# A change to a kernel

A Trainium2 kernel in Tile for eight cores. Each change is traced through the code before it is run; then its result is given, and at the end why.

## The inputs

From the reference program:

~~~python
D_MODEL = 2048
BATCH = 1
SEQ = 512
DEPTH = 1
DA_HEADS = 4
DA_QK_DIM = 64
DA_V_DIM = 128
Q_BLOCK = 128
HG_HEADS = 6
HG_K_DIM = 128
HG_V_DIM = 128
HG_CHUNK = 16
NSA_HEADS = 6
NSA_KV_HEADS = 2
NSA_GROUP = NSA_HEADS // NSA_KV_HEADS
NSA_DIM = 128
CMP_LEN = 32
CMP_STRIDE = 16
CMP_HIDDEN = 256
SLC_BLOCK = 64
SLC_TOPK = 16
SLC_Q_BLOCK = 64
WINDOW = 512
WIN_Q_BLOCK = 128
FORCE_BONUS = 1.0e4
D_A = DA_HEADS * DA_V_DIM
D_B = HG_HEADS * HG_V_DIM
D_C = NSA_HEADS * NSA_DIM
D_MIX = D_A + D_B + D_C
D_FF = ((8 * D_MODEL // 3 + 255) // 256) * 256
IN_SIZES = (
    DA_HEADS * 2 * DA_QK_DIM, DA_HEADS * 2 * DA_QK_DIM, D_A,
    HG_HEADS * HG_K_DIM, HG_HEADS * HG_K_DIM, D_B, D_B,
    D_C,
    NSA_KV_HEADS * NSA_DIM, NSA_KV_HEADS * NSA_DIM,
    NSA_KV_HEADS * NSA_DIM, NSA_KV_HEADS * NSA_DIM,
    NSA_KV_HEADS * NSA_DIM, NSA_KV_HEADS * NSA_DIM,
    NSA_HEADS * 3,
)
D_IN = sum(IN_SIZES)
kernel_name = "hymba_diffattn_hgrn2_nsa_trunk"
~~~

The reference program's inputs, by name, type and shape, before any split over the cores:

~~~text
x: bfloat16 [1, 512, 2048]
attn_norm: bfloat16 [1, 2048]
w_in: bfloat16 [1, 2048, 6930]
da_lam_q1: bfloat16 [1, 64]
da_lam_k1: bfloat16 [1, 64]
da_lam_q2: bfloat16 [1, 64]
da_lam_k2: bfloat16 [1, 64]
da_norm: bfloat16 [1, 4, 128]
hg_gamma: bfloat16 [1, 768]
hg_norm: bfloat16 [1, 6, 128]
nsa_pe_k: bfloat16 [1, 32, 128]
nsa_pe_v: bfloat16 [1, 32, 128]
nsa_ck_w1: bfloat16 [1, 4096, 256]
nsa_ck_w2: bfloat16 [1, 256, 128]
nsa_cv_w1: bfloat16 [1, 4096, 256]
nsa_cv_w2: bfloat16 [1, 256, 128]
w_out: bfloat16 [1, 2048, 2048]
ffn_norm: bfloat16 [1, 2048]
w_gate: bfloat16 [1, 2048, 5632]
w_up: bfloat16 [1, 2048, 5632]
w_down: bfloat16 [1, 5632, 2048]
final_norm: bfloat16 [2048]
~~~

## The kernel

This version passes the check below.

~~~python
import numpy as np
import ml_dtypes
from concourse import mybir
import concourse.bass as bass
ALU = mybir.AluOpType
ACT = mybir.ActivationFunctionType
AX = mybir.AxisListType
BF = mybir.dt.bfloat16
F32 = mybir.dt.float32
U8 = mybir.dt.uint8
RG = [list(range(8))]
ALL = ("core_a", "core_b", "hbm")
NEG = -1.0e30
EPS = 1e-6
def input_shard_spec():
    return {
        "nsa_pe_k": (None, ALL, None),
        "nsa_pe_v": (None, ALL, None),
        "nsa_ck_w1": (None, ALL, None),
        "nsa_cv_w1": (None, ALL, None),
        "w_out": (None, None, ALL),
        "ffn_norm": (None, ALL),
        "w_gate": (None, None, ALL),
        "w_up": (None, None, ALL),
        "w_down": (None, ALL, None),
    }
def _constants():
    i = np.arange(128)
    u, t = i[:, None], i[None, :]
    c = {}
    lev = []
    lmask = [(u == t)]
    for l in range(7):
        same = (u >> l) == (t >> l)
        right = ((t >> l) & 1) == 1
        lev.append(same & np.where(right, u <= t, u > t))
        lmask.append(((u >> (l + 1)) == (t >> (l + 1))) & (((u >> l) & 1) == 0) & right)
    incl, suff = (u <= t), (u > t)
    same_tok = (u % 16) == (t % 16)
    c["cb"] = np.concatenate(
        [np.eye(128), np.ones((128, 128))] + lev + [incl, suff, same_tok], axis=1
    ).astype(ml_dtypes.bfloat16)
    c["lm"] = np.stack(lmask, 1).reshape(128, 1024).astype(np.uint8)
    pm = np.zeros((8, 128, 512 + 64 + 64), np.float32)
    pf = np.zeros((8, 128, 8), np.float32)
    for core in range(8):
        p, br = core % 2, (core // 2) % 2
        for s, blk in enumerate((p, 3 - p)):
            q = blk * 128 + i
            k0 = 0 if s == 0 else 256
            keys = k0 + np.arange(256)
            pm[core, :, 256 * s:256 * s + 256] = np.where(keys[None, :] <= q[:, None], 0, NEG)
            ends = np.arange(32) * 16 + 31
            ok = ends[None, :] <= q[:, None]
            ok[:, 31] = False
            pm[core, :, 512 + 32 * s:544 + 32 * s] = np.where(ok, 0, NEG)
            pm[core, :, 576 + 32 * s:608 + 32 * s] = ok
            pf[core, :, s] = np.where(q < 511, 0.0, 1e30) if br else 1e30
            pf[core, :, 2 + s] = (511 - q) if br else 0
        pf[core, :, 4] = 1 - br
        pf[core, :, 5] = br
    c["pm"] = pm.astype(ml_dtypes.bfloat16)
    c["pf"] = pf
    return c
def kernel(tc, ins, outs):
    nc = tc.nc
    V, S, T, G = nc.vector, nc.scalar, nc.tensor, nc.gpsimd
    out = outs[0]
    C = _constants()
    d_cb = nc.inline_tensor(C["cb"], name="c_cb")
    d_lm = nc.inline_tensor(C["lm"], name="c_lm")
    d_pm = nc.inline_tensor(C["pm"], name="c_pm")
    d_pf = nc.inline_tensor(C["pf"], name="c_pf")
    pid = nc.sync.partition_id()
    pv = nc.vector.partition_id()
    par = nc.sync.snap(pid % 2)
    hh = nc.sync.snap(pid % 6)
    aa = nc.sync.snap(pid // 2)
    gg = nc.sync.snap(pid // 4)
    jb = nc.sync.snap((pid // 2) % 2)
    from contextlib import ExitStack
    es = ExitStack()
    with tc.block(schedule_with_timeline_sim=True), es:
        cp = es.enter_context(tc.sbuf_pool(name="const", bufs=1))
        wk = es.enter_context(tc.sbuf_pool(name="work", bufs=1))
        ld = nc.sync.dma_start
        def lda(out_, in_, after):
            first = out_[0:1]
            last = after[0:1]
            while len(first.shape) > 2:
                first = first[:, 0]
            while len(last.shape) > 2:
                last = last[:, 0]
            ld(out=first[:, 0:1], in_=last[:, 0:1])
            ld(out=out_, in_=in_)
        def gather(dst, src):
            with tc.collective(replica_groups=RG, shared_outs=[dst], sems=1) as cc:
                (recv,) = cc.sems
                inc = cc.remote_dma_broadcast_einops(dst, src, remote_sem=recv, repeat="R p f -> S p R f")
                cc.wait_inc(recv, inc, acquire=[dst])
        def gather2(*pairs):
            with tc.collective(replica_groups=RG, shared_outs=[d for d, _ in pairs], sems=len(pairs)) as cc:
                incs = [cc.remote_dma_broadcast_einops(d, sr, remote_sem=sem, repeat="R p f -> S p R f") for (d, sr), sem in zip(pairs, cc.sems)]
                for (d, _), sem, inc in zip(pairs, cc.sems, incs):
                    cc.wait_inc(sem, inc, acquire=[d])
        xb = wk.tile([128, 4, 2048], BF, name="xb", tag="X")
        cb = cp.tile([128, 128 * 12], BF, name="cb")
        ld(out=cb[:, 0:128], in_=d_cb[:, 0:128])
        gat = cp.tile([16, 128], BF, name="gat")
        ld(out=gat[:], in_=ins["attn_norm"][0].rearrange("(k p) -> k p", p=128))
        xv = ins["x"][0].rearrange("(b p) c -> p b c", p=128)
        for c0, c1 in ((0, 256), (256, 512), (512, 1024), (1024, 1536), (1536, 2048)):
            ld(out=xb[:, :, c0:c1], in_=xv[:, :, c0:c1])
        ident = cb[:, 0:128]
        ones = cb[:, 128:256]
        lev = cb[:, 256:256 + 896]
        incl = cb[:, 1152:1280]
        suff = cb[:, 1280:1408]
        samet = cb[:, 1408:1536]
        wi = ins["w_in"][0].rearrange("(k p) c -> p k c", p=128)
        wp = es.enter_context(tc.sbuf_pool(name="wp", bufs=1, side="right"))
        w_a = wp.tile([128, 16, 530], BF, name="w_a", tag="SA")
        w_c = wp.tile([128, 16, 512], BF, name="w_c", tag="SB")
        w_q = wp.tile([128, 16, 512], BF, name="w_q", tag="SC")
        w_v = wp.tile([128, 16, 256], BF, name="w_v", tag="SD")
        ld(out=w_a[:, :, 0:128], in_=wi[:, :, bass.ds(hh * 128 + 1536, 128)])
        ld(out=w_a[:, :, 128:146], in_=wi[:, :, 6912:6930])
        ld(out=w_a[:, :, 274:402], in_=wi[:, :, bass.ds(aa * 128 + par * 512 + 512, 128)])
        ld(out=w_a[:, :, 402:530], in_=wi[:, :, bass.ds(jb * 512 + gg * 128 + par * 256 + 5888, 128)])
        ld(out=w_a[:, :, 146:274], in_=wi[:, :, bass.ds(hh * 128 + 2304, 128)])
        ld(out=cb[:, 128:], in_=d_cb[:, 128:])
        w1 = cp.tile([128, 2, 4, 256], BF, name="w1")
        pe4 = cp.tile([4, 2, 128], BF, name="pe4")
        for n, (a, pe) in enumerate((("nsa_ck_w1", "nsa_pe_k"), ("nsa_cv_w1", "nsa_pe_v"))):
            ld(out=w1[:, n], in_=ins[a][0].rearrange("(l p) c -> p l c", p=128))
            ld(out=pe4[:, n], in_=ins[pe][0])
        pm = cp.tile([128, 640], BF, name="pm")
        ld(out=pm[:], in_=d_pm[bass.ds(pid, 1)].rearrange("o p c -> (o p) c"))
        pf = cp.tile([128, 8], F32, name="pf")
        ld(out=pf[:], in_=d_pf[bass.ds(pid, 1)].rearrange("o p c -> (o p) c"))
        lamv = cp.tile([128, 4, 64], BF, name="lamv")
        for n, a in enumerate(("da_lam_q1", "da_lam_k1", "da_lam_q2", "da_lam_k2")):
            ld(out=lamv[:, n, :], in_=ins[a][0:1, :].to_broadcast([128, 64]))
        dan = cp.tile([128, 1], BF, name="dan")
        ld(out=dan[:], in_=ins["da_norm"][0, bass.ds(aa, 1), :].rearrange("o p -> p o"))
        ld(out=w_c[:], in_=wi[:, :, 5376:5888])
        ld(out=w_q[:, :, 0:128], in_=wi[:, :, bass.ds(aa * 128, 128)])
        lda(w_q[:, :, 128:512], wi[:, :, bass.ds(gg * 384 + 4608, 384)], w_q[:, :, 0:128])
        lm = cp.tile([128, 8, 128], U8, name="lm")
        ld(out=lm[:], in_=d_lm[:, :].rearrange("p (l t) -> p l t", l=8))
        wgs, wus, wdr = ins["w_gate"][0], ins["w_up"][0], ins["w_down"][0]
        chain = []
        def ldc(out_, in_):
            lda(out_, in_, chain[-3])
            chain.append(out_)
        epsT = cp.tile([128, 1], F32, name="epsT")
        V.memset(epsT[:], EPS)
        mhalf = cp.tile([128, 4], F32, name="mhalf")
        G.memset(mhalf[:], -0.5)
        S.preload_act_table_set("natural_log_exp_and_others")
        onesf = cp.tile([128, 128], F32, name="onesf")
        V.memset(onesf[:], 1.0)
        identf = cp.tile([128, 128], F32, name="identf")
        V.tensor_copy(out=identf[:], in_=ident)
        sametf = cp.tile([128, 128], F32, name="sametf")
        V.tensor_copy(out=sametf[:], in_=samet)
        pp = es.enter_context(tc.psum_pool(name="pp", bufs=2))
        r = wk.tile([128, 4], F32, name="r")
        ssq = wk.tile([128, 4], F32, name="ssq")
        junk = wk.tile([128, 2048], BF, name="junk", tag="JC")
        junk2 = wk.tile([128, 2048], BF, name="junk2", tag="J")
        def rsqrt_mean(dst, src, n, rows=128):
            S.activation(out=dst, in_=src, func=ACT.Ln, bias=epsT[0:rows], scale=1.0 / n)
            S.activation(out=dst, in_=dst, func=ACT.Exp, scale=-0.5)
        hT = wk.tile([128, 16, 512], BF, name="hT", tag="hT")
        gatf = wk.tile([128, 16], F32, name="gatf")
        pga = pp.tile([128, 16], BF, name="pga", tag="tr", bufs=1)
        T.transpose(pga[:], gat[:], ident[0:16, 0:16])
        V.tensor_copy(out=gatf[:], in_=pga[:])
        for k in range(16):
            pt = pp.tile([128, 4, 128], BF, name="pt", tag="w", bufs=4)
            for b in range(4):
                T.transpose(pt[:, b, :], xb[:, b, 128 * k:128 * k + 128], ident)
            if k % 2 == 0:
                V.tensor_scalar(out=hT[:, k, :], in0=pt[:].rearrange("p b t -> p (b t)"), scalar1=gatf[:, k:k + 1], scalar2=None, op0=ALU.mult)
            else:
                S.activation(out=hT[:, k, :], in_=pt[:].rearrange("p b t -> p (b t)"), func=ACT.Copy, scale=gatf[:, k:k + 1])
        for b in range(4):
            if b % 2 == 0:
                S.activation(out=junk[:], in_=xb[:, b, :], func=ACT.Square, accum_out=ssq[:, b:b + 1])
            else:
                V.scalar_tensor_tensor(out=junk2[:], in0=xb[:, b, :], scalar=1.0, in1=xb[:, b, :], op0=ALU.mult, op1=ALU.mult, accum_out=ssq[:, b:b + 1])
        rsqrt_mean(r[:], ssq[:], 2048)
        f = wk.tile([128, 4, 128], F32, name="f", tag="f")
        gts = wk.tile([128, 4, 18], F32, name="gts")
        for b in range(4):
            ps = pp.tile([128, 146], F32, name="psf", tag="pj")
            for k in range(16):
                T.matmul(ps[:], lhsT=hT[:, k, 128 * b:128 * b + 128], rhs=w_a[:, k, 0:146], start=k == 0, stop=k == 15)
            V.tensor_scalar(out=f[:, b, :], in0=ps[:, 0:128], scalar1=r[:, b:b + 1], scalar2=None, op0=ALU.mult)
            S.activation(out=gts[:, b, :], in_=ps[:, 128:146], func=ACT.Copy, scale=r[:, b:b + 1])
        prb = pp.tile([128, 512], F32, name="prb", tag="pj")
        for b in range(4):
            dg = wk.tile([128, 128], F32, name="dg", tag="dg", bufs=2)
            V.tensor_scalar(out=dg[:], in0=identf[:], scalar1=r[:, b:b + 1], scalar2=None, op0=ALU.mult)
            T.matmul(prb[:, 128 * b:128 * b + 128], lhsT=onesf[:], rhs=dg[:], start=True, stop=True)
        rbc = wk.tile([128, 512], F32, name="rbc")
        S.copy(out=rbc[:], in_=prb[:])
        ysend = cp.tile([128, 768], BF, name="ysend")
        ysn = cp.tile([128, 768], BF, name="ysn")
        fa = wk.tile([128, 4, 128], F32, name="fa", tag="fa")
        fl = wk.tile([128, 4, 128], F32, name="fl", tag="fl")
        lf = wk.tile([128, 4, 128], F32, name="lf", tag="lf")
        lhi = wk.tile([128, 4, 128], BF, name="lhi", tag="lhi")
        llo = wk.tile([128, 4, 128], BF, name="llo", tag="llo")
        key = wk.tile([128, 4, 128], BF, name="key", tag="key")
        V.scalar_tensor_tensor(out=fa[:], in0=f[:], scalar=-1.0, in1=f[:], op0=ALU.mult, op1=ALU.max)
        S.activation(out=fl[:], in_=fa[:], func=ACT.Exp, scale=-1.0)
        S.activation(out=fl[:], in_=fl[:], func=ACT.Ln, bias=1.0)
        V.scalar_tensor_tensor(out=lf[:], in0=f[:], scalar=0.0, in1=fl[:], op0=ALU.min, op1=ALU.subtract)
        V.tensor_copy(out=lhi[:], in_=lf[:])
        V.tensor_tensor(out=llo[:], in0=lf[:], in1=lhi[:], op=ALU.subtract)
        V.tensor_tensor(out=fa[:], in0=lf[:], in1=f[:], op=ALU.subtract)
        S.activation(out=key[:], in_=fa[:], func=ACT.Exp)
        qhg = wk.tile([128, 512], BF, name="qhg")
        qda = wk.tile([128, 2, 256], BF, name="qda")
        qns = wk.tile([128, 3, 256], BF, name="qns")
        G.memset(qda[:], 0.0)
        def proj_d(dst, wt, col, quse):
            n = 256 if quse else 512
            ps = pp.tile([128, n], F32, name="psd", tag="pj")
            src = hTq if quse else hT
            for k in range(16):
                T.matmul(ps[:], lhsT=wt[:, k, col:col + 128], rhs=src[:, k, :], start=k == 0, stop=k == 15)
            V.tensor_tensor(out=dst, in0=ps[:], in1=(rbq if quse else rbc)[:], op=ALU.mult)
        xs = wk.tile([128, 2, 512], BF, name="xs", tag="xs")
        xr = wk.tile([128, 2, 8, 512], BF, name="xr", tag="X")
        for n in range(2):
            proj_d(xs[:, n], w_a, 274 + 128 * n, False)
        gather2((xr[:, 0], xs[:, 0]), (xr[:, 1], xs[:, 1]))
        proj_d(qhg[:], w_a, 146, False)
        kT = wk.tile([128, 512], BF, name="kT")
        pk = pp.tile([128, 4, 128], BF, name="pk", tag="tr", bufs=1)
        for b in range(4):
            T.transpose(pk[:, b, :], key[:, b, :], ident)
        S.copy(out=kT[:], in_=pk[:].rearrange("p b t -> p (b t)"))
        lda(w_v[:, :, 0:128], wi[:, :, bass.ds(hh * 128 + 3072, 128)], w_q[:, :, 0:128])
        w2 = cp.tile([128, 2, 2, 128], BF, name="w2")
        for n, a in enumerate(("nsa_ck_w2", "nsa_cv_w2")):
            ld(out=w2[:, n], in_=ins[a][0].rearrange("(l p) c -> p l c", p=128))
        lda(w_v[:, :, 128:256], wi[:, :, bass.ds(hh * 128 + 3840, 128)], w_q[:, :, 0:128])
        hgn = cp.tile([128, 1], BF, name="hgn")
        ld(out=hgn[:], in_=ins["hg_norm"][0, bass.ds(hh, 1), :].rearrange("o p -> p o"))
        wo = cp.tile([128, 16, 256], BF, name="wo", tag="wo")
        lda(wo[:], ins["w_out"][0].rearrange("(k p) c -> p k c", p=128), w_v[:, :, 0:128])
        pq = pv % 2
        hTq = wk.tile([128, 16, 256], BF, name="hTq", tag="hTq")
        rbq = wk.tile([128, 256], F32, name="rbq", tag="rbq")
        hTc = wk.tile([128, 16, 32, 4], BF, name="hTc", tag="JC")
        rbcc = wk.tile([128, 32, 4], F32, name="rbcc")
        cof = (pv % 4) * 4
        V.tensor_copy(out=hTc[:], in_=hT[:].rearrange("p k (m i) -> p k m i", i=16)[:, :, :, bass.ds(cof, 4)])
        V.tensor_copy(out=rbcc[:], in_=rbc[:].rearrange("p (m i) -> p m i", i=16)[:, :, bass.ds(cof, 4)])
        for s, blk in enumerate((pq, 3 - pq)):
            V.tensor_copy(out=hTq[:, :, 128 * s:128 * s + 128], in_=hT[:, :, bass.ds(blk * 128, 128)])
            V.tensor_copy(out=rbq[:, 128 * s:128 * s + 128], in_=rbc[:, bass.ds(blk * 128, 128)])
        gq = wk.tile([128, 2, 9], F32, name="gq")
        gv4 = gts[:].rearrange("p b (g c) -> p b g c", g=2)
        for s, blk in enumerate((pq, 3 - pq)):
            V.tensor_copy(out=gq[:, s:s + 1, :], in_=gv4[:, bass.ds(blk, 1), bass.ds(pv // 4, 1), :].rearrange("p b g c -> p (b g) c"))
        peT = cp.tile([128, 2, 4], BF, name="peT")
        ppe = pp.tile([128, 2, 4], BF, name="ppe", tag="tr", bufs=1)
        for n in range(2):
            T.transpose(ppe[:, n], pe4[:, n], ident[0:4, 0:4])
        V.tensor_copy(out=peT[:], in_=ppe[:])
        selc = wk.tile([128, 2, 2, 32, 4], BF, name="selc")
        for n in range(2):
            for g in range(2):
                ps = pp.tile([128, 32, 4], F32, name="psc", tag="pj")
                for k in range(16):
                    T.matmul(ps[:].rearrange("p m i -> p (m i)"), lhsT=w_c[:, k, 256 * n + 128 * g:256 * n + 128 * g + 128], rhs=hTc[:, k].rearrange("p m i -> p (m i)"), start=k == 0, stop=k == 15)
                tmp = wk.tile([128, 32, 4], F32, name="tmpc", tag="tmpc", bufs=2)
                V.tensor_tensor(out=tmp[:], in0=ps[:], in1=rbcc[:], op=ALU.mult)
                V.tensor_tensor(out=selc[:, n, g], in0=tmp[:], in1=peT[:, n:n + 1, :].to_broadcast([128, 32, 4]), op=ALU.add)
        hidp = wk.tile([128, 2, 2, 64], BF, name="hidp")
        for n in range(2):
            ps = pp.tile([128, 2, 64], F32, name="psh", tag="pj")
            for h2 in range(2):
                for i in range(4):
                    T.matmul(ps[:, h2, :].rearrange("p (g m) -> p g m", g=2), lhsT=w1[:, n, i, 128 * h2:128 * h2 + 128], rhs=selc[:, n, :, :, i], start=i == 0, stop=i == 3)
            V.tensor_copy(out=hidp[:, n], in_=ps[:])
        hidr = wk.tile([128, 8, 256], BF, name="hidr", tag="J")
        gather(hidr[:], hidp[:].rearrange("p a b c -> p (a b c)"))
        E = wk.tile([128, 9, 512], BF, name="E", tag="E")
        for b in range(4):
            for half in range(2):
                ps = pp.tile([128, 4, 128], F32, name="pse", tag="w", bufs=4)
                for n, lx in enumerate((lhi, llo)):
                    if half == 0:
                        T.matmul(ps[:].rearrange("p l t -> p (l t)"), lhsT=lx[:, b, :], rhs=lev[:, 0:512], start=n == 0, stop=n == 1)
                    else:
                        T.matmul(ps[:, 0:3].rearrange("p l t -> p (l t)"), lhsT=lx[:, b, :], rhs=lev[:, 512:896], start=n == 0, stop=n == 1)
                for n, lx in enumerate((lhi, llo)):
                    if half == 1:
                        T.matmul(ps[:, 3], lhsT=lx[:, b, :], rhs=incl if b % 2 else suff, start=n == 0, stop=n == 1)
                S.activation(out=E[:, 4 * half:4 * half + 4, 128 * b:128 * b + 128], in_=ps[:], func=ACT.Exp)
        ps9 = pp.tile([128, 4, 128], F32, name="ps9", tag="w", bufs=4)
        for b in range(4):
            terms = [(b, incl if b >= 2 else suff)]
            if b == 3:
                terms.append((2, ones))
            if b == 0:
                terms.append((1, ones))
            seq = [(lx, bb, m) for (bb, m) in terms for lx in (lhi, llo)]
            for n, (lx, bb, m) in enumerate(seq):
                T.matmul(ps9[:, b], lhsT=lx[:, bb, :], rhs=m, start=n == 0, stop=n == len(seq) - 1)
        S.activation(out=E[:, 8, :], in_=ps9[:].rearrange("p b t -> p (b t)"), func=ACT.Exp)
        ps = pp.tile([128, 256], F32, name="psd", tag="pj")
        for k in range(16):
            T.matmul(ps[:], lhsT=w_q[:, k, 0:128], rhs=hTq[:, k, :], start=k == 0, stop=k == 15)
        for c in range(2):
            sl = slice(64 * c, 64 * c + 64)
            V.tensor_tensor(out=qda[sl, c], in0=ps[sl], in1=rbq[sl], op=ALU.mult)
        kx = wk.tile([128, 2, 512], BF, name="kx")
        vx = wk.tile([128, 512], BF, name="vx", tag="vx")
        tv = wk.tile([128, 2, 4, 128], BF, name="tv")
        pe2 = (pv // 2) * 2
        def take_kv(n):
            V.tensor_copy(out=kx[:, n:n + 1], in_=xr[:, n, bass.ds(pe2, 1), :])
            V.tensor_copy(out=vx[:].unsqueeze(1), in_=xr[:, n, bass.ds(pe2 + 1, 1), :])
            pk = pp.tile([128, 4, 128], BF, name="pkv", tag="tr", bufs=1)
            for b in range(4):
                T.transpose(pk[:, b], vx[:, 128 * b:128 * b + 128], ident)
            S.copy(out=tv[:, n], in_=pk[:])
        def attend(qT, n, scale, win):
            kTt = kx[:, n]
            sa = pp.tile([128, 256], F32, name="sa", tag="w", bufs=4)
            sb = pp.tile([128, 512], F32, name="sb", tag="w", bufs=4)
            T.matmul(sa[:], lhsT=qT[:, 0:128], rhs=kTt[:, 0:256], start=True, stop=False)
            T.matmul(sa[:], lhsT=ident, rhs=pm[:, 0:256], start=False, stop=True)
            T.matmul(sb[:, 0:256], lhsT=qT[:, 128:256], rhs=kTt[:, 0:256], start=True, stop=True)
            T.matmul(sb[:, 256:512], lhsT=qT[:, 128:256], rhs=kTt[:, 256:512], start=True, stop=False)
            T.matmul(sb[:, 256:512], lhsT=ident, rhs=pm[:, 256:512], start=False, stop=True)
            nm = wk.tile([128, 2], F32, name="nm", tag="nm", bufs=3)
            V.tensor_reduce(out=nm[:, 0:1], in_=sa[:], axis=AX.X, op=ALU.max, negate=True)
            V.tensor_reduce(out=nm[:, 1:2], in_=sb[:], axis=AX.X, op=ALU.max, negate=True)
            if win:
                V.scalar_tensor_tensor(out=nm[:], in0=nm[:], scalar=scale, in1=pf[:, 0:2], op0=ALU.mult, op1=ALU.min)
            else:
                V.tensor_scalar(out=nm[:], in0=nm[:], scalar1=scale, scalar2=None, op0=ALU.mult)
            P = wk.tile([128, 768], BF, name="P", tag="P", bufs=2)
            rs = wk.tile([128, 2], F32, name="rs", tag="rs", bufs=3)
            S.activation(out=P[:, 0:256], in_=sa[:], func=ACT.Exp, scale=scale, bias=nm[:, 0:1], accum_out=rs[:, 0:1])
            S.activation(out=P[:, 256:768], in_=sb[:], func=ACT.Exp, scale=scale, bias=nm[:, 1:2], accum_out=rs[:, 1:2])
            ptp = pp.tile([128, 6, 128], BF, name="ptp", tag="w", bufs=4)
            for c in range(6):
                T.transpose(ptp[:, c], P[:, 128 * c:128 * c + 128], ident)
            pT = wk.tile([128, 6, 128], BF, name="pT", tag="pT", bufs=2)
            (S.copy if win else V.tensor_copy)(out=pT[:], in_=ptp[:])
            o = pp.tile([128, 2, 128], F32, name="o", tag="o", bufs=1)
            for c in range(2):
                T.matmul(o[:, 0], lhsT=pT[:, c], rhs=tv[:, n, c], start=c == 0, stop=c == 1)
            for c in range(4):
                T.matmul(o[:, 1], lhsT=pT[:, 2 + c], rhs=tv[:, n, c], start=c == 0, stop=c == 3)
            return o, rs, nm
        lp = wk.tile([128, 2, 64], F32, name="lp")
        lv4 = lamv[:].rearrange("p (a two) d -> p a two d", two=2)
        V.tensor_tensor(out=lp[:], in0=lv4[:, :, 0], in1=lv4[:, :, 1], op=ALU.mult)
        ls = wk.tile([128, 2], F32, name="ls")
        V.tensor_reduce(out=ls[:], in_=lp[:], axis=AX.X, op=ALU.add)
        S.activation(out=ls[:], in_=ls[:], func=ACT.Exp)
        nlam = wk.tile([128, 1], F32, name="nlam")
        V.tensor_tensor(out=nlam[:], in0=ls[:, 1:2], in1=ls[:, 0:1], op=ALU.subtract)
        V.tensor_scalar(out=nlam[:], in0=nlam[:], scalar1=-0.2, scalar2=None, op0=ALU.add)
        dang = wk.tile([128, 1], F32, name="dang")
        V.tensor_scalar(out=dang[:], in0=dan[:], scalar1=0.8, scalar2=None, op0=ALU.mult)
        ol = wk.tile([128, 2, 2], F32, name="ol")
        od = wk.tile([128, 2, 128], F32, name="od")
        dss = wk.tile([128, 2], F32, name="dss")
        ya = wk.tile([128, 2, 128], BF, name="ya")
        take_kv(0)
        take_kv(1)
        o0, rs0, _ = attend(qda[:, 0], 0, 0.125, False)
        V.reciprocal(out=ol[:, 0], in_=rs0[:])
        for s in range(2):
            V.tensor_scalar(out=od[:, s], in0=o0[:, s], scalar1=ol[:, 0, s:s + 1], scalar2=None, op0=ALU.mult)
        pg = pp.tile([128, 8, 31], F32, name="pg", tag="tr", bufs=1)
        hv = hidr[:].rearrange("p r (x m) -> p r x m", m=32)
        for rr in range(8):
            of = 0 if rr < 4 else 1
            T.matmul(pg[:], lhsT=ident, rhs=hv[:, rr, :, of:of + 31], start=rr == 0, stop=rr == 7)
        hx = wk.tile([128, 4, 31], F32, name="hx")
        V.tensor_copy(out=hx[:], in_=pg[:].rearrange("p (x g) m -> p x g m", g=2)[:, :, bass.ds(pv // 4, 1), :].rearrange("p x g m -> p (x g) m"))
        h3 = wk.tile([128, 4, 31], F32, name="h3")
        V.tensor_tensor(out=h3[:], in0=hx[:], in1=hx[:], op=ALU.mult)
        V.tensor_scalar(out=h3[:], in0=h3[:], scalar1=0.044715, scalar2=1.0, op0=ALU.mult, op1=ALU.add)
        V.tensor_tensor(out=h3[:], in0=h3[:], in1=hx[:], op=ALU.mult)
        V.tensor_scalar(out=h3[:], in0=h3[:], scalar1=-25.0, scalar2=None, op0=ALU.max)
        S.activation(out=h3[:], in_=h3[:], func=ACT.Exp, scale=-2.0 * 0.7978845608028654)
        S.activation(out=h3[:], in_=h3[:], func=ACT.Ln, bias=1.0)
        S.activation(out=h3[:], in_=h3[:], func=ACT.Exp, scale=-1.0)
        gl = wk.tile([128, 4, 31], BF, name="gl")
        V.tensor_tensor(out=gl[:], in0=hx[:], in1=h3[:], op=ALU.mult)
        pkc = pp.tile([128, 32], F32, name="pkc", tag="tr", bufs=1)
        for h2 in range(2):
            T.matmul(pkc[:, 0:31], lhsT=w2[:, 0, h2], rhs=gl[:, h2], start=h2 == 0, stop=h2 == 1)
        kcT = wk.tile([128, 31], BF, name="kcT")
        V.tensor_copy(out=kcT[:], in_=pkc[:, 0:31])
        pvc = pp.tile([31, 128], F32, name="pvc", tag="tr", bufs=1)
        for h2 in range(2):
            T.matmul(pvc[:], lhsT=gl[:, 2 + h2], rhs=w2[:, 1, h2], start=h2 == 0, stop=h2 == 1)
        vc = wk.tile([31, 128], BF, name="vc")
        V.tensor_copy(out=vc[:], in_=pvc[:])
        for j in range(3):
            proj_d(qns[:, j, :], w_q, 128 + 128 * j, True)
        xres = cp.tile([128, 4, 256], BF, name="xres")
        ld(out=xres[:], in_=ins["x"][0].rearrange("(b p) c -> p b c", p=128)[:, :, bass.ds(pid * 256, 256)])
        gff = cp.tile([128, 2], BF, name="gff")
        ld(out=gff[:], in_=ins["ffn_norm"][0].rearrange("(k p) -> p k", p=128))
        gu0, gu1 = [None] * 16, [None] * 16
        def ld_gu(dst, lst, hf, k0, n):
            for m, a in enumerate((wgs, wus)):
                ldc(dst[:, :, m], a.rearrange("(k p) c -> p k c", p=128)[:, k0:k0 + n, 352 * hf:352 * hf + 352])
            for k in range(n):
                lst[k0 + k] = dst[:, k]
        chain.extend((w_v[:, :, 0:128], w_v[:, :, 128:256], wo[:]))
        wg0 = wp.tile([128, 11, 2, 352], BF, name="wg0", tag="SA")
        ld_gu(wg0[:, 0:6], gu0, 0, 0, 6)
        ld_gu(wg0[:, 6:11], gu0, 0, 6, 5)
        wg1 = wp.tile([128, 11, 2, 352], BF, name="wg1", tag="SB")
        ld_gu(wg1[:, 0:5], gu0, 0, 11, 5)
        ld_gu(wg1[:, 5:11], gu1, 1, 0, 6)
        for l in range(9):
            hs = 1 << l
            for side, src in ((0, kT), (1, qhg)):
                ev = E[:, l, :].rearrange("p (n two h) -> p n two h", two=2, h=hs)[:, :, side, :]
                sv = src[:].rearrange("p (n two h) -> p n two h", two=2, h=hs)[:, :, side, :]
                G.tensor_tensor(out=ev, in0=ev, in1=sv, op=ALU.mult)
        AT = wk.tile([128, 4, 128], BF, name="AT", tag="lhi")
        def level(l):
            ps = pp.tile([128, 4, 128], F32, name="psl", tag="w", bufs=4)
            for b in range(4):
                sl = slice(128 * b, 128 * b + 128)
                if l == 0:
                    T.matmul(ps[:, b], lhsT=kT[:, sl], rhs=qhg[:, sl], start=True, stop=True)
                else:
                    T.matmul(ps[:, b], lhsT=E[:, l - 1, sl], rhs=E[:, l - 1, sl], start=True, stop=True)
            if l == 0:
                V.tensor_tensor(out=AT[:], in0=ps[:], in1=lm[:, 0:1, :].to_broadcast([128, 4, 128]), op=ALU.mult)
            else:
                V.copy_predicated(out=AT[:], mask=lm[:, l:l + 1, :].to_broadcast([128, 4, 128]), data=ps[:])
        scl = 128.0 ** -0.5
        gsg = wk.tile([128, 2, 9], F32, name="gsg")
        V.tensor_scalar(out=gsg[:], in0=gq[:], scalar1=-80.0, scalar2=None, op0=ALU.max)
        S.activation(out=gsg[:], in_=gsg[:], func=ACT.Exp, scale=-1.0)
        V.tensor_scalar(out=gsg[:], in0=gsg[:], scalar1=1.0, scalar2=None, op0=ALU.add)
        V.reciprocal(out=gsg[:], in_=gsg[:])
        g3 = gsg[:].rearrange("p s (j c) -> p s j c", c=3)
        gb = wk.tile([128, 2, 3], F32, name="gb")
        V.tensor_scalar(out=gb[:], in0=g3[:, :, :, 1], scalar1=pf[:, 4:5], scalar2=None, op0=ALU.mult)
        V.scalar_tensor_tensor(out=gb[:], in0=g3[:, :, :, 2], scalar=pf[:, 5:6], in1=gb[:], op0=ALU.mult, op1=ALU.add)
        psc = pp.tile([128, 2, 3, 32], F32, name="pscc", tag="tr", bufs=1)
        for s in range(2):
            for j in range(3):
                T.matmul(psc[:, s, j, 0:31], lhsT=qns[:, j, 128 * s:128 * s + 128], rhs=kcT[:], start=True, stop=False)
                T.matmul(psc[:, s, j, 0:31], lhsT=ident, rhs=pm[:, 512 + 32 * s:543 + 32 * s], start=False, stop=True)
        cm = wk.tile([128, 2, 3, 1], F32, name="cm")
        V.tensor_reduce(out=cm[:].rearrange("p s j o -> p s (j o)"), in_=psc[:, :, :, 0:31], axis=AX.X, op=ALU.max)
        ce = wk.tile([128, 2, 3, 32], F32, name="ce")
        V.memset(ce[:], 0.0)
        for s in range(2):
            V.tensor_tensor(out=ce[:, s, :, 0:31], in0=psc[:, s, :, 0:31], in1=cm[:, s].to_broadcast([128, 3, 31]), op=ALU.subtract)
        S.activation(out=ce[:], in_=ce[:], func=ACT.Exp, scale=scl)
        for s in range(2):
            V.tensor_tensor(out=ce[:, s], in0=ce[:, s], in1=pm[:, 576 + 32 * s:608 + 32 * s].unsqueeze(1).to_broadcast([128, 3, 32]), op=ALU.mult)
        cs = wk.tile([128, 2, 3, 1], F32, name="cs")
        V.tensor_reduce(out=cs[:].rearrange("p s j o -> p s (j o)"), in_=ce[:], axis=AX.X, op=ALU.add)
        V.tensor_scalar(out=cs[:], in0=cs[:], scalar1=1e-30, scalar2=None, op0=ALU.max)
        V.reciprocal(out=cs[:], in_=cs[:])
        V.scalar_tensor_tensor(out=cs[:].rearrange("p s j o -> p s (j o)"), in0=g3[:, :, :, 0], scalar=0.5, in1=cs[:].rearrange("p s j o -> p s (j o)"), op0=ALU.mult, op1=ALU.mult)
        cpb = wk.tile([128, 2, 3, 32], BF, name="cpb")
        for s in range(2):
            V.tensor_tensor(out=cpb[:, s], in0=ce[:, s], in1=cs[:, s].to_broadcast([128, 3, 32]), op=ALU.mult)
        pct = pp.tile([32, 6, 128], BF, name="pct", tag="tr", bufs=1)
        for s in range(2):
            for j in range(3):
                T.transpose(pct[:, 3 * s + j], cpb[:, s, j], ident)
        cpT = wk.tile([32, 6, 128], BF, name="cpT")
        S.copy(out=cpT[:], in_=pct[:])
        yc = wk.tile([128, 3, 2, 128], F32, name="yc")
        for s in range(2):
            pco = pp.tile([128, 3, 128], F32, name="pco", tag="tr", bufs=1)
            for j in range(3):
                T.matmul(pco[:, j], lhsT=cpT[0:31, 3 * s + j], rhs=vc[:], start=True, stop=True)
            S.copy(out=yc[:, :, s], in_=pco[:])
        o1, rs1, _ = attend(qda[:, 1], 0, 0.125, False)
        V.reciprocal(out=ol[:, 1], in_=rs1[:])
        V.tensor_scalar(out=ol[:, 1], in0=ol[:, 1], scalar1=nlam[:], scalar2=None, op0=ALU.mult)
        dsq = wk.tile([128, 2, 128], F32, name="dsq")
        for s in range(2):
            V.scalar_tensor_tensor(out=od[:, s], in0=o1[:, s], scalar=ol[:, 1, s:s + 1], in1=od[:, s], op0=ALU.mult, op1=ALU.add)
            S.activation(out=dsq[:, s], in_=od[:, s], func=ACT.Square, accum_out=dss[:, s:s + 1])
        rsqrt_mean(dss[:], dss[:], 128)
        for s in range(2):
            S.activation(out=ya[:, s], in_=od[:, s], func=ACT.Copy, scale=dss[:, s:s + 1])
        pk = pp.tile([128, 2, 128], BF, name="pk3", tag="o", bufs=1)
        for s in range(2):
            T.transpose(pk[:, s], ya[:, s], ident)
        S.activation(out=ysend[:, 512:768], in_=pk[:].rearrange("p b t -> p (b t)"), func=ACT.Copy, scale=dang[:])
        yda = wk.tile([128, 8, 256], BF, name="yda", tag="JC")
        gather(yda[:], ysend[:, 512:768])
        ycb = wk.tile([128, 3, 2, 128], BF, name="ycb", tag="ycb")
        yn = wk.tile([128, 3, 8, 256], BF, name="yn", tag="X")
        ys = wk.tile([128, 3, 2, 2, 256], BF, name="ys", tag="ys")
        def nsa_head(j):
            o, rs, nm = attend(qns[:, j, :], 1, scl, True)
            ex = wk.tile([128, 2], F32, name="ex", tag="ex", bufs=2)
            S.activation(out=ex[:], in_=nm[:], func=ACT.Exp)
            V.tensor_tensor(out=ex[:], in0=ex[:], in1=pf[:, 2:4], op=ALU.mult)
            V.tensor_tensor(out=ex[:], in0=ex[:], in1=rs[:], op=ALU.add)
            V.reciprocal(out=ex[:], in_=ex[:])
            V.tensor_tensor(out=ex[:], in0=ex[:], in1=gb[:, :, j], op=ALU.mult)
            for s in range(2):
                V.scalar_tensor_tensor(out=ycb[:, j, s], in0=o[:, s], scalar=ex[:, s:s + 1], in1=yc[:, j, s], op0=ALU.mult, op1=ALU.add)
            pk = pp.tile([128, 2, 128], BF, name="pk4", tag="tr", bufs=1)
            for s in range(2):
                T.transpose(pk[:, s], ycb[:, j, s], ident)
            S.copy(out=ysn[:, 256 * j:256 * j + 256], in_=pk[:].rearrange("p b t -> p (b t)"))
            if j == 1:
                gather2(*((yn[:, i], ysn[:, 256 * i:256 * i + 256]) for i in range(2)))
                sum_branches(0)
                sum_branches(1)
        def sum_branches(j):
            for g in range(2):
                V.tensor_tensor(out=ys[:, j, g], in0=yn[:, j, 4 * g:4 * g + 2], in1=yn[:, j, 4 * g + 2:4 * g + 4], op=ALU.add)
        nsa_head(0)
        for l in range(4):
            level(l)
        nsa_head(1)
        for l in range(4, 8):
            level(l)
        AO = wk.tile([128, 6, 128], BF, name="AO", tag="AO")
        po = pp.tile([128, 2, 128], F32, name="po1", tag="w", bufs=4)
        T.matmul(po[:, 0], lhsT=E[:, 7, 0:128], rhs=E[:, 7, 128:256], start=True, stop=True)
        T.matmul(po[:, 1], lhsT=E[:, 7, 256:384], rhs=E[:, 7, 384:512], start=True, stop=True)
        S.copy(out=AO[:, 0:2], in_=po[:])
        po = pp.tile([128, 4, 128], F32, name="po2", tag="w", bufs=4)
        for s in range(2):
            T.matmul(po[:, 2 * s:2 * s + 2].rearrange("p a t -> p (a t)"), lhsT=E[:, 8, 128 * s:128 * s + 128], rhs=E[:, 8, 256:512], start=True, stop=True)
        S.copy(out=AO[:, 2:6], in_=po[:])
        tvh = wk.tile([128, 4, 128], BF, name="tvh", tag="xs")
        gf = [wk.tile([128, 2, 128], F32, name="gf%d" % n, tag=("rbcf", "lfh")[n]) for n in range(2)]
        sgt = [wk.tile([128, 2, 128], F32, name="sgt%d" % n, tag=("flh", "fah")[n]) for n in range(2)]
        for b in range(4):
            ps = pp.tile([128, 256], F32, name="pst", tag="pj")
            for k in range(16):
                T.matmul(ps[:], lhsT=hT[:, k, 128 * b:128 * b + 128], rhs=w_v[:, k, :], start=k == 0, stop=k == 15)
            S.activation(out=tvh[:, b], in_=ps[:, 0:128], func=ACT.Copy, scale=r[:, b:b + 1])
            V.tensor_scalar(out=gf[b // 2][:, b % 2], in0=ps[:, 128:256], scalar1=r[:, b:b + 1], scalar2=-40.0, op0=ALU.mult, op1=ALU.max)
            if b % 2:
                sg = sgt[b // 2]
                S.activation(out=sg[:], in_=gf[b // 2][:], func=ACT.Exp, scale=-1.0)
                S.activation(out=sg[:], in_=sg[:], func=ACT.Ln, bias=1.0)
                S.activation(out=sg[:], in_=sg[:], func=ACT.Exp, scale=-1.0)
                V.tensor_tensor(out=sg[:], in0=sg[:], in1=gf[b // 2][:], op=ALU.mult)
        pairs = {0: [(0, AT[:, 0])], 1: [(0, AO[:, 0]), (1, AT[:, 1])],
                 2: [(0, AO[:, 2]), (1, AO[:, 4]), (2, AT[:, 2])],
                 3: [(0, AO[:, 3]), (1, AO[:, 5]), (2, AO[:, 1]), (3, AT[:, 3])]}
        poh = pp.tile([128, 4, 128], F32, name="poh", tag="w", bufs=4)
        for b in range(4):
            for n, (s, a) in enumerate(pairs[b]):
                T.matmul(poh[:, b], lhsT=a, rhs=tvh[:, s, 0:128], start=n == 0, stop=n == b)
        hgnf = wk.tile([128, 1], F32, name="hgnf")
        V.tensor_copy(out=hgnf[:], in_=hgn[:])
        for hb in range(2):
            hss = wk.tile([128, 2], F32, name="hss%d" % hb)
            yb = wk.tile([128, 2, 128], BF, name="yb%d" % hb, tag=("key", "llo")[hb])
            for n in range(2):
                osq = wk.tile([128, 128], F32, name="osq", tag="osq", bufs=2)
                S.activation(out=osq[:], in_=poh[:, 2 * hb + n], func=ACT.Square, accum_out=hss[:, n:n + 1])
            rsqrt_mean(hss[:], hss[:], 128)
            pk = pp.tile([128, 2, 128], BF, name="pk2", tag="tr", bufs=1)
            for n in range(2):
                V.scalar_tensor_tensor(out=yb[:, n], in0=poh[:, 2 * hb + n], scalar=hss[:, n:n + 1], in1=sgt[hb][:, n], op0=ALU.mult, op1=ALU.mult)
                T.transpose(pk[:, n, :], yb[:, n, :], ident)
            S.activation(out=ysend[:, 256 * hb:256 * hb + 256], in_=pk[:].rearrange("p b t -> p (b t)"), func=ACT.Copy, scale=hgnf[:])
        yhg = wk.tile([128, 2, 8, 256], BF, name="yhg", tag="E")
        gather2((yhg[:, 0], ysend[:, 0:256]), (yhg[:, 1], ysend[:, 256:512]))
        nsa_head(2)
        gather(yn[:, 2], ysn[:, 512:768])
        sum_branches(2)
        fin = cp.tile([128, 256], BF, name="fin")
        for c in range(8):
            ld(out=fin[16 * c:16 * c + 16, :], in_=ins["final_norm"][256 * c:256 * c + 256].unsqueeze(0).to_broadcast([16, 256]))
        slot = [(0, 0), (1, 0), (1, 1), (0, 1)]
        xp = wk.tile([128, 4, 256], F32, name="xp", tag="rsum")
        def nsa_terms(b, j):
            p, s = slot[b]
            return [(ys[:, j, g, p, 128 * s:128 * s + 128], 10 + 3 * g + j) for g in range(2)]
        for b2 in range(2):
            pso = pp.tile([128, 2, 256], F32, name="pso", tag="pj")
            for b in (2 * b2, 2 * b2 + 1):
                p, s = slot[b]
                mm = [(yda[:, 2 * a + p, 128 * s:128 * s + 128], a) for a in range(4)] + nsa_terms(b, 0) + nsa_terms(b, 1)
                for n, (l, kk) in enumerate(mm):
                    T.matmul(pso[:, b % 2], lhsT=l, rhs=wo[:, kk, :], start=n == 0, stop=n == 7)
            V.tensor_tensor(out=xp[:, 2 * b2:2 * b2 + 2], in0=pso[:], in1=xres[:, 2 * b2:2 * b2 + 2], op=ALU.add)
        x2 = wk.tile([128, 4, 256], BF, name="x2", tag="f")
        ss2 = wk.tile([128, 4], F32, name="ss2")
        hgs = wk.tile([128, 4, 2, 128], BF, name="hgs", tag="fa")
        gfff = wk.tile([128, 2], F32, name="gfff")
        G.tensor_copy(out=gfff[:], in_=gff[:])
        hgr = wk.tile([128, 4, 8, 256], BF, name="hgr", tag="X")
        ssr = wk.tile([128, 4, 8, 1], F32, name="ssr")
        r2 = wk.tile([128, 4], F32, name="r2")
        jk = wk.tile([128, 256], BF, name="jk")
        def rsqrt_pool(dst, src, n, w):
            V.tensor_scalar(out=dst, in0=src, scalar1=1.0 / n, scalar2=EPS, op0=ALU.mult, op1=ALU.add)
            G.tensor_tensor(out=dst, in0=dst, in1=mhalf[:, 0:w], op=ALU.pow)
        for b in range(4):
            pso = pp.tile([128, 256], F32, name="pso2", tag="pj")
            mm = [(yhg[:, b // 2, h, 128 * (b % 2):128 * (b % 2) + 128], 4 + h) for h in range(6)] + nsa_terms(b, 2)
            for n, (l, kk) in enumerate(mm):
                T.matmul(pso[:], lhsT=l, rhs=wo[:, kk, :], start=n == 0, stop=n == 7)
            V.tensor_tensor(out=x2[:, b], in0=pso[:], in1=xp[:, b], op=ALU.add)
            if b == 0:
                S.activation(out=jk[:, 0:1], in_=x2[:, 0, 0:1], func=ACT.Silu)
            S.activation(out=jk[:], in_=x2[:, b], func=ACT.Square, accum_out=ss2[:, b:b + 1])
            pk = pp.tile([128, 2, 128], BF, name="pk5", tag="tr", bufs=1)
            for j in range(2):
                T.transpose(pk[:, j], x2[:, b, 128 * j:128 * j + 128], ident)
            for j in range(2):
                V.tensor_scalar(out=hgs[:, b, j], in0=pk[:, j], scalar1=gfff[:, j:j + 1], scalar2=None, op0=ALU.mult)
            gather2((hgr[:, b], hgs[:, b].rearrange("p j t -> p (j t)")), (ssr[:, b], ss2[:, b:b + 1]))
            V.tensor_reduce(out=r2[:, b:b + 1], in_=ssr[:, b].rearrange("p r b -> p b r"), axis=AX.X, op=ALU.add)
            rsqrt_pool(r2[:, b:b + 1], r2[:, b:b + 1], 2048, 1)
        chain.extend([hgr[:, 0, 0]] * 3)
        wg2 = wp.tile([128, 10, 2, 352], BF, name="wg2", tag="SC")
        ld_gu(wg2[:, 0:5], gu1, 1, 6, 5)
        ld_gu(wg2[:, 5:10], gu1, 1, 11, 5)
        wdq = wk.tile([128, 2, 2048], BF, name="wdq", tag="hTq")
        ldc(wdq[:, 0], wdr[0:128])
        ldc(wdq[:, 1], wdr[128:256])
        wdv = wp.tile([128, 2, 2048], BF, name="wdv", tag="SD")
        ldc(wdv[:, 0], wdr[256:384])
        ldc(wdv[:, 1], wdr[384:512])
        wdh = wk.tile([128, 2, 2048], BF, name="wdh", tag="hT")
        ldc(wdh[:, 0], wdr[512:640])
        G.memset(wdh[64:128, 1], 0.0)
        ldc(wdh[0:64, 1], wdr[640:704])
        wdn = [wdq[:, 0], wdq[:, 1], wdv[:, 0], wdv[:, 1], wdh[:, 0], wdh[:, 1]]
        hgv = hgr[:].rearrange("p h r (j t) -> p h (r j) t", j=2)
        part = wk.tile([128, 2, 2048], BF, name="part", tag="E")
        rvt = cp.tile([128, 2, 2048], BF, name="rvt", tag="wo")
        fog = [wk.tile([128, 2048], BF, name="fog%d" % n, tag=("JC", "J")[n]) for n in range(2)]
        def finish_block(b):
            rv = rvt[:, b % 2]
            if b < 3:
                ps = wk.tile([128, 1024], F32, name="rsum", tag="rsum")
                V.tensor_tensor(out=ps[:], in0=rv[:, 0:1024], in1=rv[:, 1024:2048], op=ALU.add)
                V.tensor_tensor(out=ps[:, 0:512], in0=ps[:, 0:512], in1=ps[:, 512:1024], op=ALU.add)
                V.tensor_tensor(out=ps[:, 0:256], in0=ps[:, 0:256], in1=ps[:, 256:512], op=ALU.add)
            else:
                ps = pp.tile([128, 256], F32, name="psr", tag="o", bufs=1)
                for rr in range(8):
                    T.matmul(ps[:], lhsT=ident, rhs=rv[:, 256 * rr:256 * rr + 256], start=rr == 0, stop=rr == 7)
            fsq = wk.tile([128, 1], F32, name="fsq", tag="fsq", bufs=2)
            S.activation(out=jk[:], in_=ps[:, 0:256], func=ACT.Square, accum_out=fsq[:])
            tot = wk.tile([128, 256], F32, name="tot", tag="rbq")
            V.tensor_tensor(out=tot[:], in0=ps[:, 0:256], in1=fin[:], op=ALU.mult)
            pr = pp.tile([128, 1], F32, name="pr", tag="tr", bufs=1)
            T.matmul(pr[:], lhsT=sametf[:], rhs=fsq[:], start=True, stop=True)
            fr = wk.tile([128, 1], F32, name="fr", tag="fr", bufs=2)
            rsqrt_pool(fr[:], pr[:], 2048, 1)
            fo = wk.tile([128, 256], BF, name="fo", tag="fo", bufs=2)
            V.tensor_scalar(out=fo[:], in0=tot[:], scalar1=fr[:], scalar2=None, op0=ALU.mult)
            fg = fog[b % 2]
            with tc.collective(replica_groups=RG, shared_outs=[fg[:]], sems=1) as cc:
                (recv,) = cc.sems
                inc = cc.remote_dma_broadcast_einops(fg[:].rearrange("p (c f) -> p c f", c=8), fo[:], remote_sem=recv, repeat="R (c p) f -> S (R p) c f", sizes={"c": 8, "p": 16})
                cc.wait_inc(recv, inc, acquire=[fg[:]])
            nc.sync.dma_start(out=out[0, 128 * b:128 * b + 128, :], in_=fg[:])
        act4 = wk.tile([128, 4, 704], BF, name="act4", tag="ys")
        def gate_up(b, hf):
            gu = (gu0, gu1)[hf]
            act = act4[:, b]
            pgt = pp.tile([128, 352], F32, name="pgt", tag="w", bufs=4)
            pup = pp.tile([128, 352], F32, name="pup", tag="w", bufs=4)
            for n, ps in enumerate((pgt, pup)):
                for k in range(16):
                    T.matmul(ps[:], lhsT=hgv[:, b, k], rhs=gu[k][:, n], start=k == 0, stop=k == 15)
            sg = wk.tile([128, 352], F32, name="sg", tag=("fl", "lf")[(b + hf) % 2])
            S.activation(out=sg[:], in_=pgt[:], func=ACT.Silu, scale=r2[:, b:b + 1])
            V.scalar_tensor_tensor(out=act[:, 352 * hf:352 * hf + 352], in0=pup[:], scalar=r2[:, b:b + 1], in1=sg[:], op0=ALU.mult, op1=ALU.mult)
        for b in range(4):
            gate_up(b, 0)
        aTs = []
        def act_t(b):
            act = act4[:, b]
            aT = wk.tile([128, 6, 128], BF, name="aT", tag="pT", bufs=2)
            pk = pp.tile([128, 6, 128], BF, name="pk6", tag="tr", bufs=1)
            for k in range(5):
                T.transpose(pk[:, k], act[:, 128 * k:128 * k + 128], ident)
            T.transpose(pk[0:64, 5], act[:, 640:704], ident)
            V.tensor_copy(out=aT[:, 0:5], in_=pk[:, 0:5])
            V.tensor_copy(out=aT[0:64, 5], in_=pk[0:64, 5])
            G.memset(aT[64:128, 5], 0.0)
            aTs.append(aT)
        def down(b):
            aT = aTs[b]
            pa = part[:, b % 2]
            for c in range(4):
                ps = pp.tile([128, 512], F32, name="psdn", tag="pj")
                for k in range(6):
                    T.matmul(ps[:], lhsT=aT[:, k], rhs=wdn[k][:, 512 * c:512 * c + 512], start=k == 0, stop=k == 5)
                if c % 2 == 0:
                    V.tensor_copy(out=pa[:, 512 * c:512 * c + 512], in_=ps[:])
                else:
                    S.copy(out=pa[:, 512 * c:512 * c + 512], in_=ps[:])
            V.tensor_tensor(out=pa[:, bass.ds(pv * 256, 256)], in0=pa[:, bass.ds(pv * 256, 256)], in1=x2[:, b], op=ALU.add)
            with tc.collective(replica_groups=RG, shared_outs=[rvt[:, b % 2]], sems=1) as cc:
                (recv,) = cc.sems
                inc = cc.remote_dma_broadcast_einops(rvt[:, b % 2].rearrange("p (r f) -> p r f", r=8), pa.rearrange("p (c f) -> p c f", c=8), remote_sem=recv, rearrange="R (S p) c f -> S (c p) R f")
                cc.wait_inc(recv, inc, acquire=[rvt[:, b % 2]])
        gate_up(0, 1)
        act_t(0)
        gate_up(1, 1)
        act_t(1)
        down(0)
        gate_up(2, 1)
        act_t(2)
        down(1)
        finish_block(0)
        gate_up(3, 1)
        act_t(3)
        down(2)
        finish_block(1)
        down(3)
        finish_block(2)
        finish_block(3)
~~~

## The check

Each version is built for the chip and then run in the instruction-level simulator with its race detector on. The run must end, and the outputs must be finite and agree with the reference within bounds. A version can fail by a data race, a semaphore race, a deadlock, NaN or inf, wrong values, a read of memory that it has not written, or a refusal by the build. The simulator fills memory that was never written with NaN and refuses most reads of bytes that still belong to an earlier tile. Tile gives a tile its slot at its first write; tiles of one tag take their slots in the order in which the code first writes them, while other ready work may be reordered; a deadlock over slots is found when the kernel is built. The race detector takes semaphore waits and drains, with what follows from them, as order. Queue order serves between TensorE's matmuls and transposes, except in the row-tile case below; on another engine it does not order a compute instruction's write after an earlier compute instruction's read, whatever the distance. It also counts as data races, when nothing orders them, two engines on one PSUM bank and 32-partition quadrant, reads included; two matmuls from different row tiles of one tiling mode into one bank and quadrant; and two Pool instructions in which different Q7 cores both read or both write the same 16 partitions, the cores being counted from each operand's start partition. A wait on an engine's compute instruction covers its earlier compute instructions. Most reads of SBUF or PSUM bytes last written under another tensor's name are refused, padding included.

## Change 1, to the kernel above

~~~diff
--- before.py
+++ after.py
@@ -661,14 +661,14 @@
                 V.tensor_tensor(out=ps[:, 0:512], in0=ps[:, 0:512], in1=ps[:, 512:1024], op=ALU.add)
                 V.tensor_tensor(out=ps[:, 0:256], in0=ps[:, 0:256], in1=ps[:, 256:512], op=ALU.add)
             else:
-                ps = pp.tile([128, 256], F32, name="psr", tag="o", bufs=1)
+                ps = pp.tile([128, 256], F32, name="psr", tag="w", bufs=4)
                 for rr in range(8):
                     T.matmul(ps[:], lhsT=ident, rhs=rv[:, 256 * rr:256 * rr + 256], start=rr == 0, stop=rr == 7)
             fsq = wk.tile([128, 1], F32, name="fsq", tag="fsq", bufs=2)
             S.activation(out=jk[:], in_=ps[:, 0:256], func=ACT.Square, accum_out=fsq[:])
             tot = wk.tile([128, 256], F32, name="tot", tag="rbq")
             V.tensor_tensor(out=tot[:], in0=ps[:, 0:256], in1=fin[:], op=ALU.mult)
-            pr = pp.tile([128, 1], F32, name="pr", tag="tr", bufs=1)
+            pr = pp.tile([128, 1], F32, name="pr", tag="o", bufs=1)
             T.matmul(pr[:], lhsT=sametf[:], rhs=fsq[:], start=True, stop=True)
             fr = wk.tile([128, 1], F32, name="fr", tag="fr", bufs=2)
             rsqrt_pool(fr[:], pr[:], 2048, 1)
@@ -695,6 +695,8 @@
         for b in range(4):
             gate_up(b, 0)
         aTs = []
+        x2pad = wk.tile([128, 2048], BF, name="x2pad")
+        G.memset(x2pad[:], 0.0)
         def act_t(b):
             act = act4[:, b]
             aT = wk.tile([128, 6, 128], BF, name="aT", tag="pT", bufs=2)
@@ -709,15 +711,12 @@
         def down(b):
             aT = aTs[b]
             pa = part[:, b % 2]
-            for c in range(4):
-                ps = pp.tile([128, 512], F32, name="psdn", tag="pj")
+            V.tensor_copy(out=x2pad[:, bass.ds(pv * 256, 256)], in_=x2[:, b])
+            for c0, cn in ((0, 512), (512, 512), (1024, 512)) + (((1536, 512),) if b < 3 else ((1536, 256), (1792, 256))):
+                ps = pp.tile([128, cn], F32, name="psdn", tag="pj")
                 for k in range(6):
-                    T.matmul(ps[:], lhsT=aT[:, k], rhs=wdn[k][:, 512 * c:512 * c + 512], start=k == 0, stop=k == 5)
-                if c % 2 == 0:
-                    V.tensor_copy(out=pa[:, 512 * c:512 * c + 512], in_=ps[:])
-                else:
-                    S.copy(out=pa[:, 512 * c:512 * c + 512], in_=ps[:])
-            V.tensor_tensor(out=pa[:, bass.ds(pv * 256, 256)], in0=pa[:, bass.ds(pv * 256, 256)], in1=x2[:, b], op=ALU.add)
+                    T.matmul(ps[:], lhsT=aT[:, k], rhs=wdn[k][:, c0:c0 + cn], start=k == 0, stop=k == 5)
+                V.tensor_tensor(out=pa[:, c0:c0 + cn], in0=ps[:], in1=x2pad[:, c0:c0 + cn], op=ALU.add)
             with tc.collective(replica_groups=RG, shared_outs=[rvt[:, b % 2]], sems=1) as cc:
                 (recv,) = cc.sems
                 inc = cc.remote_dma_broadcast_einops(rvt[:, b % 2].rearrange("p (r f) -> p r f", r=8), pa.rearrange("p (c f) -> p c f", c=8), remote_sem=recv, rearrange="R (S p) c f -> S (c p) R f")
@@ -732,9 +731,9 @@
         down(1)
         finish_block(0)
         gate_up(3, 1)
+        finish_block(1)
         act_t(3)
         down(2)
-        finish_block(1)
         down(3)
         finish_block(2)
         finish_block(3)
~~~

### Trace

**Step 1. Hunks in order.**
- Hunk 1, `finish_block`: `psr` moves from PSUM tag `o` to tag `w` (4 buffers). `pr` moves from `tr` to `o` (1 buffer).
- Hunk 2: new SBUF tile `x2pad` [128, 2048] BF in `wk`, with no tag given, so its own tag; Pool memset to 0.
- Hunk 3, `down`: VectorE copies `x2[:, b]` into `x2pad` at `pv * 256`. Chunks are (c0, cn), the last split in two for b = 3. Each evacuation is one VectorE add of `ps` and `x2pad` into `pa`. The ScalarE copies and the in-place add are removed.
- Hunk 4: `finish_block(1)` moves from after `down(2)` to before `act_t(3)`.

**Step 2. PSUM banks.** Do the tags still fit 8 banks? `w` 4, `pj` 2 (pool default `bufs=2`), `tr` 1, `o` 1: 8 in all. No new tag appears. `psr` is 256 × 4 = 1024 bytes and `pr` is 4 bytes, both within a bank. The count is unchanged.

**Step 3. PSUM slot order.** Can the new tags form a cycle? The code's writes to `o` near the end are `pk3`, the `o` tiles of the three NSA heads, then `pr` for b = 0, 1, 2, 3. Each `pr` is released after `rsqrt_pool` reads it, before any later `pr` is written. `psr` is written once, in `finish_block(3)`, after the last `gate_up(3, 1)`, whose `pgt` and `pup` are released by the Silu and the multiply. Nothing in those readers needs `psr`. `tr` is now used only by `pk6` in this phase. No cycle is found.

**Step 4. Moved `finish_block(1)`.** Is its data produced first? It reads `rvt[:, 1]`, filled by the collective in `down(1)`, which stands before `finish_block(0)`. `down(2)` writes `rvt[:, 0]`, read by `finish_block(0)`, also earlier. `down(3)` rewrites `rvt[:, 1]` after `finish_block(1)`. `rsum`, `rbq`, `fsq`, `fr`, `fo` and `fog` are taken in the order b = 0, 1, 2, 3 as before. `act_t(3)` needs a third turn of the two `pT` slots: aT0 goes to aT2 after `down(0)`, aT1 to aT3 after `down(1)`. Both downs stand earlier. Every core runs the same collective order.

**Step 5. Values in `down`.** For b = 0 the chunks are 0, 512, 1024, 1536, each 512 wide; for b = 3 they are 512, 512, 512, 256, 256, covering 2048. `x2pad` is zero except columns 256·pv to 256·pv + 255, and pv does not change between blocks, so each copy overwrites the same 256 columns and no old block stays elsewhere. With pv = 7 the columns end at 2048, in bounds. The own-shard columns then get two bf16 roundings, of `x2` into `x2pad` and of the sum, where the old ones also had two, of the matmul result and of the sum. The residual enters once per core for its own columns, as before. The values hold.

**Step 6. Operands.** `V.tensor_tensor(out=pa[...], in0=ps[:], in1=x2pad[...])` has one PSUM input and one SBUF input; the Trainium skill's PSUM page allows VectorE at most one tensor input from PSUM, so this is legal. The output is SBUF bf16. All operands start at partition 0, so the quadrant hang does not arise. The Pool memset is on SBUF.

**Step 7. Ordering on `x2pad`.** The memset on Pool precedes the VectorE copy of block 0; the copy of block 1 overwrites what the adds of block 0 read. Both are plain tile accesses outside any critical section, and Tile tracks read, write and write-after-read dependencies through access history, generating the semaphores. The dynamic slice is an ordinary access of the same tile, like the old `pa[:, bass.ds(pv * 256, 256)]`. `part` is rewritten two downs later, after its send, with the same tracking. The removed ScalarE copies carry no hand-written wait.

**Step 8. SBUF space.** `x2pad` adds 2048 × 2 = 4096 bytes per partition. The Trainium skill's SBUF page gives 224 KiB less 16 KiB of descriptor scratch, 208 KiB = 212,992 bytes. Is there room? Small tiles are padded to 32 bytes.

`cp`: cb 3072, gat 256, w1 4096, pe4 512, pm 1280, pf 32, lamv 512, dan 32, lm 1024, epsT 32, mhalf 32, onesf, identf and sametf 1536, ysend and ysn 3072, w2 1024, hgn 32, wo/rvt 8192, peT 32, xres 2048, gff 32, fin 512. Sum 27,360.

`wp`: SA 16,960 (w_a: 16 × 530 × 2), SB 16,384, SC 16,384, SD 8192. Sum 57,920.

`wk`, first part: X 16,384; r, ssq 64; JC 4096; J 4096; hT 16,384; gatf 64; f 2048 (the tile `f` alone; `x2` on its tag is 4096); gts 288; dg 1024; rbc 2048; fa, fl, lf 6144; lhi, llo, key 3072; qhg 1024; qda 1024; qns 1536; xs 2048; kT 1024; hTq 8192; rbq 1024; rbcc 512; gq 96; selc 1024; tmpc 1024; hidp 512; E 9216. Running sum 83,968.

Second part: kx 2048; vx 1024; tv 2048; nm 96; P 3072; rs 96; pT 3072; lp 512; ls, nlam, dang, ol 128; od 1024; dss 32; ya 512; hx, h3 1024; gl 256; kcT 64; vc 256; gsg 96; gb, cm 64; ce 768; cs 32; cpb 384; cpT 1536; yc 3072; dsq 1024. Running sum 106,208.

Third part: ycb 1536; ys 6144; ex 64; AO 1536; rbcf, lfh, flh, fah 4096; hgnf 32; hss 64; osq 1024; rsum 4096; ss2, gfff, r2 96; ssr 128; jk 512; fsq, fr 128; fo 1024. Sum 126,688.

Total before, with f at 2048: 27,360 + 57,920 + 126,688 = 211,968, which leaves 1024 bytes. After: 216,064, which is 3072 bytes over.

**Step 9. Can the sum be softened?** Dropping the padding of the small tiles recovers about a kilobyte at most, less than 3072. Could `x2pad` share a slot? Its call is `wk.tile([128, 2048], BF, name="x2pad")` with no `tag=`, so the default is its own name and it reuses nothing. The pools are entered on `es` and stay open to the end, so no pool's room returns. How the builder places a pool exactly is not printed; if its limit were the full 224 KiB the tile would fit.

**Step 10. Weighing.** Order, slots, operands and values close. The one thing that does not close is space: 4096 new bytes against about 1024 free. That is met at build time, before any simulation, on every schedule. The forecast is a refusal by the build for lack of SBUF; the remaining doubt is the exact limit.

Verdict before the run: the build refuses it (chance of passing: 17 in 100).

### Result

The version was refused by the build.

~~~text
ValueError: Not enough space for pool "wp" with 56.5625 kb per partition, max_allocated=0 in MemoryType.SB. There was 53.40625 kb per partition left
Pool allocated at kernel.py:121
~~~

## Trying a fix

Step 8 found it: the 4096-byte `x2pad` leaves 53.40625 kb where pool "wp" needs 56.5625, short by 3232 bytes against its estimated 3072. The repair must reuse a dead slot: `w1`, also 4096 bytes, is last read by the `psh` matmuls.

~~~diff
--- before.py
+++ after.py
@@ -130,5 +130,5 @@
         ld(out=w_a[:, :, 146:274], in_=wi[:, :, bass.ds(hh * 128 + 2304, 128)])
         ld(out=cb[:, 128:], in_=d_cb[:, 128:])
-        w1 = cp.tile([128, 2, 4, 256], BF, name="w1")
+        w1 = cp.tile([128, 2, 4, 256], BF, name="w1", tag="w1")
         pe4 = cp.tile([4, 2, 128], BF, name="pe4")
         for n, (a, pe) in enumerate((("nsa_ck_w1", "nsa_pe_k"), ("nsa_cv_w1", "nsa_pe_v"))):
@@ -696,5 +696,5 @@
             gate_up(b, 0)
         aTs = []
-        x2pad = wk.tile([128, 2048], BF, name="x2pad")
+        x2pad = cp.tile([128, 2048], BF, name="x2pad", tag="w1")
         G.memset(x2pad[:], 0.0)
         def act_t(b):
~~~

The shared slot stays 4096 bytes, so the room for "wp" returns to 57.40625 kb against 56.5625. The new wait is the Pool memset behind the early `psh` matmuls, and those need nothing from `x2pad`, so no slot cycle arises. The memset covers every byte before the adds read it. The remaining risk is a hidden fault in the moved PSUM tags or the earlier `finish_block(1)`; both appear sound on a recount. Chance of passing: 88 in 100.

The patched version passed the check.

The run confirms that the version with `x2pad` on `w1`'s slot builds and passes the check; it was not run on a chip. For the check, the patch cures the fault and keeps the whole change. It gives up the memset's freedom to run before the `psh` matmuls finish. "must reuse a dead slot" is too strong: any saving of 3232 bytes would make room. No run tested a hunk alone.

## Why change 1 failed

By the build's message, a pool must fit whole in what the others leave. A tile without `tag=` gets a default tag; no other tile shares that of `x2pad`, so it keeps a slot of its own as long as `wk` stays open on `es`. Before the change 864 bytes stayed free, which is how the kernel fitted. The pool named, "wp" on `side="right"`, is not the one that grew.

On a chip. The build refuses this version, so no program exists and nothing reaches a chip.

The trace in hindsight. The forecast was right. Step 8 decided it. Its margins are close but not exact: "which leaves 1024 bytes" and "3072 bytes over" are 864 and 3232 by the message. "Sum 57,920" for `wp` is right. Step 3's list of the late writes to `o` is right: `o0` and `o1` use the tag too, but before `pk3`. Step 4 has two slips that change nothing: among the `aT` tiles `act_t(3)` takes the second turn of the two `pT` slots, not a third, and `finish_block(3)` takes no `rsum`, since it sums into `psr`. The result settles Step 9's doubt: the limit is not 224 KiB. The refused version never reached the simulator, but the patched version keeps the same PSUM tags, chunks and call order and passed, which bears out the closures on slots, values and ordering for the hunks together.

To carry over. When a change adds an SBUF tile under a tag that no other tile uses, or one larger than its tag's slots, add up all pools in bytes against 208 KiB. If they do not fit, save the bytes anywhere; one way is to share the slot of a dead tile that is at least as large.
